# A change to a kernel

A Trainium2 kernel in Tile. Each change is traced through the code before it is run; then its result is given, and at the end why.

## The inputs

From the reference program:

~~~python
D_MODEL = 1024
BATCH = 1
SEQ = 1024
DEPTH = 2
DEC_BATCH = 8
DEC_SEQ = 8
PAST_LEN = 8192
PAGE_SIZE = 128
N_MIXERS = 2
N_CONV_LAYERS = (DEPTH + 1) // 2
N_SSM_LAYERS = DEPTH // 2
CONV_WIDTH = 31
GROUP_SIZE = 16
N_GROUPS = D_MODEL // GROUP_SIZE
STATE_DIM = 64
D_FF = int(math.ceil(8 * D_MODEL / 3 / 256)) * 256
EPS = 1e-6
DT_MIN = 1e-3
DT_MAX = 1e-1
kernel_name = "hybrid_conformer_conv_s5_decoder_step"
~~~

The reference program's inputs, by name, type and shape:

~~~text
x_prompt: float32 [1, 1024, 1024]
x_sample: float32 [8, 8, 1024]
cache_conv: float32 [1, 8, 30, 1024]
state_ssm_re: float32 [1, 8, 64, 64]
state_ssm_im: float32 [1, 8, 64, 64]
norm_mix: float32 [2, 1024]
norm_ffn: float32 [2, 1024]
norm_final: float32 [1024]
conv_w_pw1: float32 [1, 1024, 2048]
conv_b_pw1: float32 [1, 2048]
conv_w_dw: float32 [1, 31, 1024]
conv_b_dw: float32 [1, 1024]
conv_ln_g: float32 [1, 1024]
conv_ln_b: float32 [1, 1024]
conv_w_pw2: float32 [1, 1024, 1024]
ssm_lam_re: float32 [1, 64, 64]
ssm_lam_im: float32 [1, 64, 64]
ssm_log_dt: float32 [1, 64]
ssm_b_re: float32 [1, 64, 64, 16]
ssm_b_im: float32 [1, 64, 64, 16]
ssm_c_re: float32 [1, 64, 16, 64]
ssm_c_im: float32 [1, 64, 16, 64]
ssm_d: float32 [1, 1024]
ssm_w_glu: float32 [1, 1024, 2048]
ssm_b_glu: float32 [1, 2048]
ffn_w_gate: float32 [2, 1024, 2816]
ffn_w_up: float32 [2, 1024, 2816]
ffn_w_down: float32 [2, 2816, 1024]
~~~

## The kernel

This version passes the check below. Parts that the changes do not touch are left out, as marked.

~~~python
import math
from contextlib import ExitStack, contextmanager
import concourse.bass as bass
import concourse.tile as tile
from concourse import mybir
from concourse._compat import with_exitstack
F32 = mybir.dt.float32
F32R = mybir.dt.float32r
I32 = mybir.dt.int32
AF = mybir.ActivationFunctionType
ALU = mybir.AluOpType
P = 128
D = 1024
NFB = D // P
SEQ = 1024
NB, NS = 8, 8
L = 8
NCK = SEQ // L
NCOL = NB + NCK
NT = L * NCOL
DFF = 2816
NFF = DFF // P
W = 31
HIST = W - 1
WIN = HIST + NS
NM = 5
PADC = NM - 1
YLAG = 2
LAG = 2
G, C, PS = 64, 16, 64
GF = P // C
GU = GF // 2
NU = G // GU
TU = (0, 2)
NLV = 7
EPS = 1e-6
TB = 68
CH = ((0, 408), (408, 408), (816, 272))
HT, QT = NT // 2, NT // 4
NPR, NKP = NFF // 2, NFB // 2
K_GM0, K_GF0, K_GM1, K_GF1, K_GFIN = 0, 8, 16, 24, 32
K_B1V, K_B1G, K_BDW, K_LNG, K_LNB, K_BGV, K_BGG = 40, 48, 56, 64, 72, 80, 88
K_TAP = 96
K_DREP = K_TAP + NFB * W
K_GREP = K_DREP + G
K_MC = K_GREP + G
K_MJ = K_MC + C
K_SIG = K_MJ + L
K_KR, K_KI = K_SIG + 1, K_SIG + 2
K_ID = K_SIG + 4
K_RJ = K_ID + P
NK = K_RJ + P + L
@with_exitstack
def decoder_kernel(ctx: ExitStack, tc: tile.TileContext, A):
    nc = tc.nc
    V, S, PE, GP, SP = nc.vector, nc.scalar, nc.tensor, nc.gpsimd, nc.sync
    cpool = ctx.enter_context(tc.tile_pool(name="cpool", bufs=1))
    spool = ctx.enter_context(tc.tile_pool(name="spool", bufs=2))
    wpool = ctx.enter_context(tc.tile_pool(name="wpool", bufs=3))
    bpool = ctx.enter_context(tc.tile_pool(name="bpool", bufs=32))
    psum = ctx.enter_context(tc.tile_pool(name="psum", bufs=6, space=bass.MemoryType.PSUM))
    paux = ctx.enter_context(tc.tile_pool(name="paux", bufs=2, space=bass.MemoryType.PSUM))
    dram = ctx.enter_context(tc.tile_pool(name="dram", bufs=1, space=bass.MemoryType.DRAM))
    cst = cpool.tile([P, NK], F32, name="cst")
    ident = cst[:, K_ID : K_ID + P]
    ones = cpool.tile([P, P], F32, name="ones")
    GP.memset(ones, 1.0)
    def big(name, dt=F32):
        return bpool.tile([P, NT], dt, tag="big", name=name)
    def claim(t):
        GP.memset(t[:, :1], 0.0)
    @contextmanager
    def later(n):
        at = tc.cur_priority
        tc.cur_priority = at + n
        yield
        tc.cur_priority = at
    def col(k, i=0):
        return cst[:, k + i : k + i + 1]
    def mm_bank(name):
        return psum.tile([P, 512], F32, tag="mm", name=name)
    def aux_bank(name):
        return paux.tile([P, 512], F32, tag="aux", name=name)
    def banks(name):
        return [mm_bank(f"{name}_{i}") for i in range(3)]
    def fetch_weight(src, name):
        w = wpool.tile([P, D], F32, tag="w", name=name, bufs=3)
        SP.dma_start(w, src)
        return w, name
    def split_weight(w, name):
        wh = wpool.tile([P, D], F32R, tag="wg", name=f"{name}h", bufs=6)
        S.activation(wh, w, AF.Copy)
        wl = wpool.tile([P, D], F32R, tag="wg", name=f"{name}l", bufs=6)
        V.tensor_sub(wl, w, wh.bitcast(F32))
        return wh, wl
    def load_weight(src, name):
        return split_weight(*fetch_weight(src, name))
    def product(ps, w, wcols, x, first, last, chunks=range(len(CH))):
        wh, wl = w[0][:, wcols], w[1][:, wcols]
        for i, (a, b) in enumerate(((wh, x[0]), (wh, x[1]), (wl, x[0]))):
            for c in chunks:
                o, n = CH[c]
                PE.matmul(ps[c][:, :n], a, b[:, o : o + n], start=first and i == 0, stop=last and i == 2)
    def kcols(k):
        return slice(k * P, (k + 1) * P)
    def split_scaled(x, gain, name):
        h = big(f"{name}h", F32R)
        S.activation(h, x, AF.Copy, scale=gain)
        lo = big(f"{name}l", F32R)
        V.scalar_tensor_tensor(lo, x, gain, h.bitcast(F32), op0=ALU.mult, op1=ALU.subtract)
        return h, lo
    def split(x, name):
        h = big(f"{name}h", F32R)
        S.activation(h, x, AF.Copy)
        lo = big(f"{name}l", F32R)
        V.tensor_sub(lo, x, h.bitcast(F32))
        return h, lo
    def feature_sum(accs, o, n, scale, add, name):
        nb = n // TB
        ps = aux_bank(f"{name}ps")
        for c in range(nb):
            b = o + c * TB
            for i, acc in enumerate(accs):
                PE.matmul(
                    ps[:TB, c : c + 1], acc[:, b : b + TB], ones[:, 0:1], start=i == 0, stop=i == len(accs) - 1
                )
        s = spool.tile([TB, nb], F32, tag="st", name=f"{name}s", bufs=8)
        V.tensor_scalar(s, ps[:TB, :nb], scale, add, op0=ALU.mult, op1=ALU.add)
        return s
    def inv_sqrt(s, name, E=V, between=lambda: None):
        sh = list(s.shape)
        q, t = [spool.tile(sh, F32, tag="st", name=f"{name}{i}", bufs=8) for i in "qt"]
        V.tensor_scalar(q.bitcast(I32), s.bitcast(I32), -0.5, float(0x5F3759DF), op0=ALU.mult, op1=ALU.add)
        for _ in range(3):
# ... lines 135 to 144 left out
        return q
    def diagonal(q, o, n, name, place=big, E=V):
        dg = place(f"{name}dg")
        nb = n // TB
        E.tensor_mul(
            dg[:TB, :n].rearrange("p (c t) -> p c t", t=TB),
            ident[:TB, :TB].unsqueeze(1).to_broadcast([TB, nb, TB]),
            q[:, :nb].unsqueeze(2).to_broadcast([TB, nb, TB]),
        )
        return dg
    def spread(q, out, o, n, name, place=big, at=0):
        dg = diagonal(q, o, n, name, place)
        for i, (co, cn) in enumerate(CH):
            if o <= co < o + n:
                ps = aux_bank(f"{name}p{i}")
                PE.matmul(ps[:, :cn], ones[:TB], dg[:TB, co - o : co - o + cn], start=True, stop=True)
                S.activation(out[:, co - at : co - at + cn], ps[:, :cn], AF.Copy)
    def spread_steps(q, ps, o, n, name, E):
        dg = diagonal(q, o, n, name, E=E)
        for j in range(o // NCOL, (o + n) // NCOL):
            PE.matmul(
                ps[:, :NCOL],
                cst[:TB, K_RJ + L - j : K_RJ + L - j + P],
                dg[:TB, j * NCOL - o : (j + 1) * NCOL - o],
                start=o == HT and j == o // NCOL,
                stop=o == QT and j == (o + n) // NCOL - 1,
            )
    class SquareSum:
        def __init__(self, name, piece=big, pool=lambda fb, o: False):
            self.name, self.piece, self.pool, self.k = name, piece, pool, 0
            self.acc, self.begun = None, set()
        def add(self, x, fb, o=0, n=NT):
            c = slice(o, o + n)
            E = GP if self.pool(fb, o) else V
            if self.acc is None:
                self.acc = big(f"{self.name}acc")
            acc = self.acc[:, c]
            if o not in self.begun:
                self.begun.add(o)
                S.activation(acc, x[:, c], AF.Square)
            else:
                self.k += 1
                t = self.piece(f"{self.name}sq{self.k}")
                S.activation(t[:, :n], x[:, c], AF.Square)
                E.tensor_add(acc, acc, t[:, :n])
        def inv(self, o, n, E=V):
            nm = f"{self.name}_{o}"
            return inv_sqrt(feature_sum([self.acc], o, n, 1.0 / D, EPS, nm), nm, E)
# ... lines 193 to 195 left out
    for fb in range(NFB):
# ... lines 197 to 202 left out
    for fb in range(NFB):
# ... lines 204 to 206 left out
    ss = SquareSum("r0")
    for fb in range(NFB):
        ss.add(xt[fb], fb)
    q = ss.inv(0, NT)
    rs = big("rs")
    spread(q, rs, 0, NT, "rs")
    prev = cpool.tile([TB, NT // TB], F32, name="prev")
    V.tensor_copy(prev, q)
    ssm = {}
    def ssm_parameters():
# ... lines 217 to 222 left out
        def small(keep=False, w=1):
            if keep:
                n[0] += 1
                return cpool.tile(cp, F32, name=f"sk{n[0]}")
            place = next(p for p in scratch if p[1] + w <= NT // G)
            t, o = place
            place[1] = o + w
            return t[:, o * G : (o + w) * G]
# ... lines 231 to 257 left out
        V.tensor_scalar(q, q, magic, None, op0=ALU.subtract)
# ... lines 259 to 272 left out
        V.tensor_scalar(fh, fh, 768.0, None, op0=ALU.subtract)
# ... lines 274 to 276 left out
        zc = cpool.tile([P, NLV, G], F32, name="zc")
        zs = cpool.tile([P, NLV, G], F32, name="zs")
# ... lines 279 to 282 left out
        V.tensor_scalar(tq, tr, magic, None, op0=ALU.add)
        V.tensor_scalar(tq, tq, magic, None, op0=ALU.subtract)
# ... lines 285 to 288 left out
        V.tensor_scalar(tq, tr, magic, None, op0=ALU.add)
        V.tensor_scalar(tq, tq, magic, None, op0=ALU.subtract)
# ... lines 291 to 307 left out
        V.tensor_scalar(zsf, zsf, col(K_SIG), None, op0=ALU.mult)
# ... lines 309 to 312 left out
        V.tensor_scalar(nr, ar, 1.0, None, op0=ALU.subtract)
# ... lines 314 to 325 left out
        V.tensor_scalar(t1, cfi, col(K_KI), None, op0=ALU.mult)
        V.scalar_tensor_tensor(kcr, cfr, col(K_KR), t1, op0=ALU.mult, op1=ALU.add)
        V.tensor_scalar(t1, cfr, col(K_KI), None, op0=ALU.mult)
        V.scalar_tensor_tensor(kci, cfi, col(K_KR), t1, op0=ALU.mult, op1=ALU.subtract)
        def cmul(outr, outi, xr, xi):
            V.tensor_mul(t1, xr, ar)
            V.tensor_mul(t2, xi, ai)
            V.tensor_sub(outr, t1, t2)
            V.tensor_mul(t1, xr, ai)
            V.tensor_mul(t2, xi, ar)
            V.tensor_add(outi, t1, t2)
        Ar = cpool.tile([P, G, L + 1], F32, name="Ar")
        Ai = cpool.tile([P, G, L + 1], F32, name="Ai")
# ... lines 339 to 352 left out
        ed = dram.tile([2, C, L, G, P], F32, name="edup")
        ssm.update(Ar=Ar, Ai=Ai, m8=m8, zc=zc, zs=zs, kcr=kcr, kci=kci, p8=p8, q8=q8, e=e, et=et, ed=ed)
        for nm in ("v1", "w1", "tt", "tc", "ts"):
            ssm[nm] = [dram.tile([P, D], F32, name=f"st_{nm}{fb}") for fb in range(NFB)]
    def transpose_powers():
        e, et = ssm["e"], ssm["et"]
        for b in range(2):
            ps = aux_bank(f"et{b}")
            for j in range(4):
                jj = b * 4 + j
                PE.transpose(ps[:, j * P : (j + 1) * P], e[:, jj * P : (jj + 1) * P], ident)
            S.activation(et[:, b * 512 : (b + 1) * 512], ps, AF.Copy)
    def replicate_powers(c0, n):
        et, ed = ssm["et"], ssm["ed"]
        for c in range(c0, c0 + n):
            for r in range(2):
                S.dma_start(
                    ed[r, c].rearrange("j g h -> g j h"),
                    et[r * G : (r + 1) * G, : L * P].rearrange("g (j h) -> g j h", h=P),
                )
    def ssm_tables(pool, u):
        fb, half = u // 2, u % 2
# ... lines 375 to 377 left out
        def buf():
            n[0] += 1
            if pool is None:
                return big(f"b{u}_{n[0]}")[:, :576]
            return pool.tile([P, 576], F32, tag="b", name=f"b{u}_{n[0]}", bufs=5)
        def keep(t, kind):
            SP.dma_start(ssm[kind][fb][:, half * 512 : (half + 1) * 512], t[:, :512])
# ... lines 385 to 389 left out
        bw = bv[:, :512].rearrange("p (r g q) -> p r g q", r=2, q=PS)
        yield
        sb = [P, 2, GU, PS]
        V.tensor_mul(bw, bw, cst[:, K_GREP + g0 : K_GREP + g0 + GU].unsqueeze(1).unsqueeze(3).to_broadcast(sb))
# ... lines 394 to 402 left out
        else:
            bc = pool.tile([P, 5, GU, C], F32, tag="bc", name=f"bc{u}", bufs=1)
            xb = pool.tile([P, 3, GU, C], F32, tag="xb", name=f"xb{u}", bufs=1)
# ... lines 406 to 421 left out
        V.tensor_mul(x0, x0, bc[:, 4])
        xr = buf()
        S.activation(
            xr[:, :512].rearrange("p (g c j) -> p g c j", c=C, j=L),
            x0.unsqueeze(3).to_broadcast([P, GU, C, L]),
            AF.Copy,
        )
        yield
        ps = aux_bank(f"kr{u}")
        for g in range(GU):
            PE.matmul(ps[:, g * P : (g + 1) * P], xr[:, g * P : (g + 1) * P], wev[:, g, :, :L], start=True, stop=True)
        V.tensor_mul(
            dd,
# ... lines 435 to 442 left out
        V.tensor_scalar(tv, kv, col(K_MJ, 0), None, op0=ALU.mult)
# ... lines 444 to 448 left out
    def rotations(fb):
        gs = slice(fb * GF, (fb + 1) * GF)
        tcos, tsin, t1 = [big(f"rot{fb}_{i}") for i in range(3)]
        cv, sv, tmp = [t[:, :D].rearrange("p (g n) -> p g n", n=NCK) for t in (tcos, tsin, t1)]
        GP.tensor_copy(cv[:, :, 0], ssm["zc"][:, 0, gs])
        GP.tensor_copy(sv[:, :, 0], ssm["zs"][:, 0, gs])
        for lv in range(NLV):
            k = 1 << lv
# ... lines 457 to 461 left out
            ta = tmp[:, :, :k]
            GP.tensor_mul(c1, c0, ck)
            GP.tensor_mul(ta, s0, sk)
            GP.tensor_sub(c1, c1, ta)
            GP.tensor_mul(s1, s0, ck)
            GP.tensor_mul(ta, c0, sk)
            GP.tensor_add(s1, s1, ta)
        SP.dma_start(ssm["tc"][fb], tcos[:, :D])
        SP.dma_start(ssm["ts"][fb], tsin[:, :D])
    ASUM = {
# ... lines 472 to 479 left out
    BSUM = {
# ... lines 481 to 488 left out
    def operand(out, n, spec, get, E, temp):
        x = get(spec[0])
        if len(spec) > 1:
            t = temp()
            (E.tensor_add if spec[2] > 0 else E.tensor_sub)(t, x, get(spec[1]))
            x = t
        S.activation(out[:, :n], x, AF.Copy)
        V.tensor_sub(out[:, n : 2 * n], x, out[:, :n].bitcast(F32))
    def halfprod(ps, a, ac, an, b, first, last, subs=(0, 1), at=0):
        for i, (ah, bh) in enumerate(((0, 0), (0, 1), (1, 0))):
            for s in subs:
                bo = bh * HT + s * QT
                mm = PE.matmul(
                    ps[s - at][:, :QT],
                    a[:, ah * an + ac : ah * an + ac + P],
                    b[:, bo : bo + QT],
                    start=first and i == 0,
                    stop=last and i == 2,
                )
        return mm
    xd = [[dram.tile([P, NT], F32, name=f"xd{i}_{fb}") for fb in range(NFB)] for i in range(2)]
    td = [[dram.tile([P, 2, NT], F32, name=f"td{i}_{q}") for q in range(NPR)] for i in range(2)]
    class Mixed:
        def __init__(self, layer, gain, name, scale, pool):
            self.layer, self.gain, self.name, self.scale, self.pool = layer, gain, name, scale, pool
            self.k, self.xs, self.b, self.ratio = 0, [], {}, None
            self.ss = SquareSum(name, self.temp, lambda fb, o: fb < NFB - 2)
        def temp(self, nm=""):
            self.k += 1
            return self.pool.tile([P, HT], F32, tag="tmp", name=f"{self.name}t{self.k}", bufs=2)
        def feed(self, fb):
            x = xt[fb]
            SP.dma_start(xd[self.layer][fb], x)
            t = x if fb < NFB - 2 else big(f"{self.name}xs{fb}")
            squares = lambda: [self.ss.add(x, fb, o, HT) for o in (0, HT)]
            if t is x:
                squares()
            V.scalar_tensor_tensor(t, x, col(self.gain, fb), self.scale, op0=ALU.mult, op1=ALU.mult)
            self.xs.append(t)
            if fb % 2 and fb < NFB - 1:
                self.combine(4, fb // 2)
            if t is not x:
                squares()
        def combine(self, i, p):
            def get(w):
                return self.xs[2 * p + int(w[0]) - 1][:, (int(w[1]) - 1) * HT : int(w[1]) * HT]
            self.b[i, p] = big(f"{self.name}b{i}_{p}", F32R)
            operand(self.b[i, p], HT, BSUM[i], get, V if p == NKP - 1 or p % 2 and i != 4 else GP, self.temp)
        def some(self, i):
            for p in range(NKP):
                if (i, p) not in self.b:
                    self.combine(i, p)
        def before(self, i):
            if i == 4:
                self.some(4)
                self.some(2)
        def after(self, i, last):
            if i == 4:
                self.some(3)
                self.sums_after = last
            elif i == 2:
                with tc.issue_after(self.sums_after.ins):
                    q = self.ss.inv(0, NT)
                t = spool.tile([TB, NT // TB], F32, tag="st", name=f"{self.name}ratio", bufs=8)
                V.reciprocal(t, prev)
                V.tensor_mul(q, q, t)
                self.ratio = big(f"{self.name}r")
                with tc.issue_after(last.ins):
                    spread(q, self.ratio, 0, NT, f"{self.name}r")
                self.some(5)
# ... lines 559 to 561 left out
    def ffn_up(layer, name, mixed, tp, extra=None):
# ... lines 563 to 572 left out
        def seven(kind, q, c, done, first=False):
            raw = {}
            nm = f"{name}{kind}{q}"
            for k, h in enumerate((("11", "22"), ("21", "12"))):
                w = wpool.tile([P, D], F32, tag="w", name=f"{nm}_{k}", bufs=3)
                SP.dma_start(w, A[kind][layer, q, :, k * D : (k + 1) * D])
                for i, b in enumerate(h):
                    raw[b] = w[:, i * 512 : (i + 1) * 512]
            for i, share in shares.items():
                g = wpool.tile([P, D], F32R, tag="wg", name=f"{nm}a{i}", bufs=6)
                operand(g, 512, ASUM[i], raw.get, GP, lambda: tp.tile([P, 512], F32, tag="ws", name=f"{nm}s{i}", bufs=2))
                ps = [mm_bank(f"{nm}m{i}_{s}") for s in range(2)]
                if first:
                    mixed.before(i)
                for p in range(NKP):
                    mm = halfprod(ps, g, p * P, 512, comb[i, p], p == 0, p == NKP - 1)
                if first:
                    mixed.after(i, mm)
                for w, sign, begin, last in share:
                    for s in range(2):
                        t, m = c[w][:, s * QT : (s + 1) * QT], ps[s][:, :QT]
                        if begin:
                            S.activation(t, m, AF.Copy, scale=float(sign))
                        else:
                            (V.tensor_add if sign > 0 else V.tensor_sub)(t, t, m)
                    if last:
                        done(w)
        for q in range(NPR):
            t0, t1 = big(f"{name}t{q}_0"), big(f"{name}t{q}_1")
            c = {"11": t0[:, :HT], "12": t0[:, HT:], "21": t1[:, :HT], "22": t1[:, HT:]}
            def gated(w):
                o = (int(w[1]) - 1) * HT
                r = mixed.ratio[:, o : o + HT]
                GP.tensor_mul(c[w], c[w], r)
                S.activation(c[w], c[w], AF.Silu)
                GP.tensor_mul(c[w], c[w], r)
            seven("gate", q, c, gated, q == 0)
            if extra is not None:
                extra(2 * q)
            t = big(f"{name}u{q}")
            u = {"21": t[:, :HT], "12": t[:, HT:]}
            u.update({w: mixed.temp() for w in ("11", "22")})
            def product(w):
                (V if w[0] == "1" else GP).tensor_mul(c[w], c[w], u[w])
            seven("up", q, u, product)
            SP.dma_start(td[layer][q][:, 0], t0)
# ... lines 619 to 621 left out
    def ffn_down(layer, name, on_chunk, on_block, before_last, tp):
        order = (2, 4, 6, 1, 3, 5, 7)
        into = {
            4: (("21", 1), ("11", 1)),
            2: (("21", 1), ("22", -1)),
            6: (("22", 1),),
            1: (("11", 1), ("22", 1)),
            3: (("12", 1), ("22", 1)),
            5: (("12", 1), ("11", -1)),
            7: (("11", 1),),
        }
        NJ = NFB // 2
        kept = {}
        def raw(side, w, p, i):
            pp = p // 2
            key = (side, w, pp, i if side == "b" and w in ("12", "21") else 0)
            n = 512 if side == "a" else HT
            if key not in kept:
                t = kept[key] = big(f"{name}{side}{w}_{pp}_{i}")
                m = min(2, NPR - 2 * pp)
                if side == "a":
                    k = ("11", "22", "21", "12").index(w)
                    SP.dma_start(
                        t[:, : m * n].rearrange("p (t c) -> p t c", t=m),
                        A["down"][layer, k, 2 * pp : 2 * pp + m].rearrange("t p c -> p t c"),
                    )
                else:
                    for e in range(m):
                        par, o = int(w[0]) - 1, (int(w[1]) - 1) * HT
                        SP.dma_start(t[:, e * n : (e + 1) * n], td[layer][2 * pp + e][:, par, o : o + HT])
            return kept[key][:, (p % 2) * n : (p % 2 + 1) * n]
        def operands(i, p, ahead=False):
            if ahead and p >= 6:
                ga = big(f"{name}da{i}_{p}", F32R)
            else:
                ga = wpool.tile([P, D], F32R, tag="wg", name=f"{name}da{i}_{p}", bufs=6)
            if ahead and p >= 3:
                gb = big(f"{name}db{i}_{p}", F32R)
            else:
                gb = tp.tile([P, NT], F32R, tag="bg", name=f"{name}db{i}_{p}", bufs=3)
            nm = f"{name}d{i}_{p}"
            operand(
                ga, 512, ASUM[i], lambda w: raw("a", w, p, i), GP,
                lambda: tp.tile([P, 512], F32, tag="ws", name=f"{nm}s", bufs=2),
            )
            operand(
                gb, HT, BSUM[i], lambda w: raw("b", w, p, i), V,
                lambda: tp.tile([P, HT], F32, tag="bs", name=f"{nm}t", bufs=2),
            )
            return ga, gb
        def quarter(j, w):
            o = (int(w[1]) - 1) * HT
            return xr[2 * j + int(w[0]) - 1][:, o : o + HT]
        def collect(i, j, bank, s):
            for w, sign in into[i]:
                c = quarter(j, w)[:, s * QT : (s + 1) * QT]
                (V.tensor_add if sign > 0 else V.tensor_sub)(c, c, bank[:, :QT])
        def piece(nm):
            return tp.tile([P, HT], F32, tag="bs", name=nm, bufs=2)
        ss = SquareSum(f"{name}n", piece)
        def done(j, w, o=None, n=HT):
            fb = 2 * j + int(w[0]) - 1
            o = (int(w[1]) - 1) * HT if o is None else o
            if on_block is not None:
                on_block(fb, o, n)
            return fb, o
        xr = []
        for i in order[:-1]:
            ps = []
            for j in range(NJ):
                bank = mm_bank if j < 3 else aux_bank
                ps.append([bank(f"{name}d{i}_{j}_{s}") for s in range(2)])
            groups = [(0, 1)] + [(p,) for p in range(2, NPR - 2)] + [(NPR - 2, NPR - 1)]
            for g in groups:
                ops = [operands(i, p) for p in g]
                for j in range(NJ):
                    for p, (ga, gb) in zip(g, ops):
                        halfprod(ps[j], ga, j * P, 512, gb, p == 0, p == NPR - 1)
            if not xr:
                for fb in range(NFB):
                    xr.append(big(f"{name}xr{fb}"))
                    SP.dma_start(xr[fb], xd[layer][fb])
                xt[:] = xr
            for j in range(NJ):
                for s in range(2):
                    collect(i, j, ps[j][s], s)
                if i == 4:
                    done(j, "21")
                if i == 3:
                    fb, o = done(j, "22")
                    ss.add(xr[fb], fb, o, HT)
                if i == 5:
                    fb, o = done(j, "12")
                    ss.add(xr[fb], fb, o, HT)
        for j in range(NJ):
            for s in range(2):
                ss.add(xr[2 * j + 1], 2 * j + 1, s * QT, QT)
        if before_last is not None:
            before_last()
        i = order[-1]
        after = iter(())
        ops = []
        def chunk(o):
            nonlocal after
            before, after = after, on_chunk(ss, o, QT)
            for _ in before:
                pass
        chunk(HT)
        chunk(HT + QT)
        for s in range(2):
            bank = [mm_bank(f"{name}d{i}_{j}_{s}") for j in range(NJ)]
            if s == 0:
                for p in range(NPR):
                    ops.append(operands(i, p, True))
                    for j in range(NJ):
                        halfprod([bank[j]], ops[p][0], j * P, 512, ops[p][1], p == 0, p == NPR - 1, (s,), s)
                    next(after, None)
            for j in range(NJ):
                if s == 1:
                    for p in range(NPR):
                        halfprod([bank[j]], ops[p][0], j * P, 512, ops[p][1], p == 0, p == NPR - 1, (s,), s)
                    next(after, None)
                collect(i, j, bank[j], s)
                fb, o = done(j, "11", s * QT, QT)
                ss.add(xr[fb], fb, o, QT)
            chunk(s * QT)
        for _ in after:
            pass
    yt = []
    with tc.tile_pool(name="conv", bufs=2) as cv:
        def pointwise(fb):
            if fb == 0:
                wv, wg = first_w
            else:
                wv = load_weight(A["pw1"][fb], f"pv{fb}")
                wg = load_weight(A["pw1"][NFB + fb], f"pg{fb}")
            pv, pg = banks(f"pv{fb}"), banks(f"pg{fb}")
            if fb == 0:
                for k in range(NFB):
                    product(pv, wv, kcols(k), xn[k], k == 0, k == NFB - 1)
                    product(pg, wg, kcols(k), xn[k], k == 0, k == NFB - 1)
            else:
                for p, w in ((pv, wv), (pg, wg)):
                    for k in range(NFB):
                        product(p, w, kcols(k), xn[k], k == 0, k == NFB - 1)
            v, sg = big(f"v{fb}"), big(f"sg{fb}")
            for p, (o, n) in zip(pv, CH):
                V.tensor_mul(v[:, o : o + n], p[:, :n], rs[:, o : o + n])
            for p, (o, n) in zip(pg, CH):
                V.tensor_mul(sg[:, o : o + n], p[:, :n], rs[:, o : o + n])
            S.activation(sg, sg, AF.Sigmoid, bias=col(K_B1G, fb))
            V.scalar_tensor_tensor(v, v, col(K_B1V, fb), sg, op0=ALU.add, op1=ALU.mult)
            return v
        def toeplitz(wr, fb, q):
            shp = [P, 2 * NM, C, L]
            t = cv.tile(shp, F32, tag="tz", name=f"tz{fb}_{q}", bufs=3)
            (V if fb >= NFB - 2 and q % 2 else GP).tensor_mul(
                t,
                wr[:, q * 2 * NM : (q + 1) * 2 * NM].unsqueeze(2).to_broadcast(shp),
                cst[:, K_MC : K_MC + C].unsqueeze(1).unsqueeze(3).to_broadcast(shp),
            )
            return t
        def relayout(fb, v):
            f0 = slice(fb * P, (fb + 1) * P)
            vj = v.rearrange("p (j n) -> p j n", n=NCOL)
            vs = dram.tile([P, L, NCK], F32, name=f"vs{fb}")
            SP.dma_start(vs, vj[:, :, NB:])
            u = big(f"u{fb}")
            uv = u[:, : GF * (PADC + NCK)].rearrange("p (g n) -> p g n", g=GF)
            GP.memset(uv[:, :, :PADC], 0.0)
            SP.dma_start(uv[:, :, PADC:], vs.rearrange("(g c) j n -> (c j) g n", g=GF))
            tail = cv.tile([P, L, 4], F32, tag="tail", name=f"tail{fb}")
            V.tensor_copy(tail, vj[:, :, NCOL - 4 :])
            SP.dma_start(A["vtail"][f0], tail)
            win = cv.tile([P, NB, WIN], F32, tag="win", name=f"win{fb}")
# ... lines 797 to 806 left out
            wr = cv.tile([P, GF * NM, L], F32, tag="wr", name=f"wr{fb}")
            SP.dma_start(wr, A["wrep"][fb])
            return uv, wr, y
        def depthwise(fb, uv, wr, y):
            yu = big(f"yu{fb}")
            yuv = yu[:, : GF * NCK].rearrange("p (g n) -> p g n", g=GF)
            ys = dram.tile([P, L, NCK], F32, name=f"ys{fb}")
# ... lines 814 to 853 left out
        def deviations(fb):
            V.scalar_tensor_tensor(yt[fb], yt[fb], col(K_BDW, fb), ln["c"], op0=ALU.add, op1=ALU.subtract)
            if fb == 0:
                S.activation(ln["q"], yt[fb], AF.Square)
            else:
                t = big(f"lnd{fb}")
                S.activation(t, yt[fb], AF.Square)
                V.tensor_add(ln["q"], ln["q"], t)
        staged, ln = [], {}
        silu = spool.tile([P, 1], F32, tag="silu", name="silu", bufs=1)
        GP.memset(silu, 0.0)
        for fb in range(NFB + LAG):
            if fb == 1:
                with later(400):
                    ssm_parameters()
            if 2 <= fb < 4:
# ... lines 870 to 872 left out
            if fb < NFB:
                staged.append(relayout(fb, pointwise(fb)))
            if 2 <= fb < NFB:
                rotations(fb - 2)
            if fb >= LAG:
                k = fb - LAG
                evac = depthwise(k, *staged[k])
                yt.append(staged[k][2])
                if k > 0:
                    with tc.issue_after(evac.ins):
                        moments(k - 1)
    with tc.tile_pool(name="lnp", bufs=2) as lp:
        def chunk_tile(tag, name, bufs=2):
            return lp.tile([P, CH[0][1]], F32, tag=tag, name=name, bufs=bufs)
# ... lines 887 to 896 left out
        def sums(o, n):
            nb = n // TB
            ps = aux_bank(f"ln{o}")
            for i, x in enumerate((ln["s"], ln["q"])):
                for k in range(nb):
                    at = i * nb + k
                    b = o + k * TB
                    mm = PE.matmul(ps[:TB, at : at + 1], x[:, b : b + TB], ones[:, 0:1], start=True, stop=True)
                    if o > 0 or i + k > 0:
                        tc.keep_in_program_order(mm)
            var, sm = [lp.tile([TB, nb], F32, tag="ls", name=f"ls{o}_{i}", bufs=6) for i in range(2)]
            V.tensor_scalar(sm, ps[:TB, :nb], 1.0 / D, None, op0=ALU.mult)
            V.tensor_scalar(var, ps[:TB, nb : 2 * nb], 1.0 / D, EPS, op0=ALU.mult, op1=ALU.add)
            return var, sm
        def scales(o, n, var, sm, between):
            sq = lp.tile(list(sm.shape), F32, tag="lm", name=f"lm{o}", bufs=2)
            V.tensor_mul(sq, sm, sm)
            V.tensor_sub(var, var, sq)
            between()
            q = inv_sqrt(var, f"lv{o}", between=between)
            V.tensor_mul(sm, sm, q)
            out = []
            for nm, t in (("r", q), ("m", sm)):
                out.append(chunk_tile(f"ln{nm}", f"ln{nm}{o}", 2))
                spread(t, out[-1], o, n, f"l{nm}{o}", lambda x: chunk_tile("dg", x), o)
            return out
        yn = [(big(f"n{fb}h", F32R), big(f"n{fb}l", F32R)) for fb in range(NFB)]
        def apply(o, n, lr, lm):
            c = slice(o, o + n)
            def low(fb):
                h, lo = yn[fb]
                V.tensor_sub(lo[:, c], yt[fb][:, c], h[:, c].bitcast(F32))
            last = [None, None]
            for fb in range(NFB):
                y = yt[fb][:, c]
                if fb > 1:
                    with tc.issue_after(last[fb % 2].ins):
                        V.tensor_mul(y, y, lr[:, :n])
                else:
                    V.tensor_mul(y, y, lr[:, :n])
                last[fb % 2] = V.tensor_sub(y, y, lm[:, :n])
                S.activation(y, y, AF.Silu, bias=col(K_LNB, fb), scale=col(K_LNG, fb))
                S.activation(yn[fb][0][:, c], y, AF.Copy)
                if fb > 0:
                    low(fb - 1)
                yield
            low(NFB - 1)
        work = iter(())
        stats = [sums(o, n) for o, n in CH]
        for (o, n), st in zip(CH, stats):
            pair = scales(o, n, *st, lambda: next(work, None))
            for _ in work:
                pass
            work = apply(o, n, *pair)
        for _ in work:
            pass
    xt = []
    with ExitStack() as st:
        mix, tp, tab = [st.enter_context(tc.tile_pool(name=nm, bufs=2)) for nm in ("mix0", "up0", "tab")]
        ahead = 3
        p2w = [load_weight(A["pw2"][fb], f"pw2_{fb}") for fb in range(ahead)]
        p2p = [[None] * len(CH) for _ in range(ahead)]
        for ci in range(len(CH)):
            for fb in range(ahead):
                p2p[fb][ci] = mm_bank(f"p2_{fb}_{ci}")
            for k in range(NFB):
                for fb in range(ahead):
                    product(p2p[fb], p2w[fb], kcols(k), yn[k], k == 0, k == NFB - 1, (ci,))
            if ci == 0:
                for fb in range(NFB):
                    xt.append(big(f"xr{fb}"))
                    SP.dma_start(xt[fb], A["xT"][fb * P : (fb + 1) * P])
            for fb in range(ahead):
                o, n = CH[ci]
                V.tensor_add(xt[fb][:, o : o + n], xt[fb][:, o : o + n], p2p[fb][ci][:, :n])
        scale0 = big("scale0")
        spread(prev, scale0, 0, NT, "scale0")
        mixed = Mixed(0, K_GF0, "f0", scale0, mix)
        for fb in range(ahead):
            mixed.feed(fb)
        for fb in range(ahead, NFB):
            t = xt[fb]
            w = load_weight(A["pw2"][fb], f"pw2_{fb}")
# ... lines 980 to 984 left out
            mixed.feed(fb)
            if fb < ahead + 2:
                rotations(NFB - 2 + fb - ahead)
            if fb == ahead:
                for u in range(TU[0], TU[1]):
                    with later(1000):
                        for _ in ssm_tables(tab, u):
                            pass
        def tables(f):
            if f < NU - TU[1]:
                for _ in ssm_tables(tab, f + TU[1]):
                    pass
        ffn_up(0, "f0", mixed, tp, tables)
    stash = {}
    def load_stash(fb):
        stash[fb] = {}
        for nm in ("v1", "w1", "tt", "tc", "ts"):
            if fb >= 3 and nm in ("tc", "ts"):
                t = wpool.tile([P, D], F32, tag="wg", name=f"ld_{nm}{fb}", bufs=6)
            else:
                t = big(f"ld_{nm}{fb}")
            SP.dma_start(t[:, :D], ssm[nm][fb])
            stash[fb][nm] = t
    hs = [dram.tile([P, L, NCOL], F32, name=f"hs{fb}") for fb in range(NFB)]
    rsu = cpool.tile([P, NCOL], F32, name="rsu")
    step_ps = []
    def store_x(fb, o, n):
        js = slice(o // NCOL, (o + n) // NCOL)
        SP.dma_start(hs[fb][:, js], xt[fb][:, o : o + n].rearrange("p (j n) -> p j n", n=NCOL))
    def step_scales(ss, o, n):
        E = V if o == QT else GP
        q = ss.inv(o, n, E)
        V.tensor_copy(prev[:, o // TB : (o + n) // TB], q)
        yield
        yield
        if not step_ps:
            step_ps.append(aux_bank("steps"))
        spread_steps(q, step_ps[0], o, n, f"steps{o}", E)
    with tc.tile_pool(name="down0", bufs=2) as tp:
        ffn_down(0, "f0", step_scales, store_x, lambda: load_stash(0), tp)
    yn = []
    su = {}
    def load_u(fb):
        su[fb] = big(f"su{fb}").rearrange("p (g n) -> p g n", g=GF)
        return SP.dma_start(su[fb], hs[fb].rearrange("(g c) j n -> (c j) g n", g=GF))
    with tc.tile_pool(name="ssm", bufs=6) as sm:
        s0 = sm.tile([P, G, NB], F32, tag="s0", name="s0", bufs=1)
        pend = sm.tile([P, G, NB], F32, tag="pend", name="pend", bufs=1)
        fc = sm.tile([P, G], F32, tag="fc", name="fc", bufs=1)
        fs = sm.tile([P, G], F32, tag="fs", name="fs", bufs=1)
        def swapped(fb):
            if fb == 0:
                for h in range(2):
                    x = su[fb][:, h * GU : (h + 1) * GU]
                    V.tensor_mul(x, x, step_ps[0][:, :NCOL].unsqueeze(1).to_broadcast([P, GU, NCOL]))
                V.tensor_copy(rsu, step_ps[0][:, :NCOL])
            else:
                GP.tensor_mul(su[fb], su[fb], rsu.unsqueeze(1).to_broadcast([P, GF, NCOL]))
            st = stash[fb]
            v1 = st["v1"][:, :D].rearrange("p (g h q) -> p g h q", h=2, q=PS)
            v1s = big(f"v1s{fb}")
            v1x = v1s[:, :D].rearrange("p (g h q) -> p g h q", h=2, q=PS)
# ... lines 1047 to 1053 left out
        def state_inputs(fb, hf):
            st, uv = stash[fb], su[fb]
            pst = aux_bank(f"pq{fb}_{hf}")
            p1 = [mm_bank(f"p1_{fb}_{hf}_{pr}") for pr in range(2)]
            halves[fb, hf] = p1, pst
            for k in range(GU):
                gl = hf * GU + k
                p1v = p1[k // 2][:, : 2 * NCOL].rearrange("p (g n) -> p g n", g=2)
                PE.matmul(
                    p1v[:, k % 2], st["v1v"][:, gl].rearrange("p h q -> p (h q)"), uv[:, gl], start=True, stop=True
                )
                PE.matmul(
                    pst[:, k * NCK : (k + 1) * NCK],
                    st["v1x"][:, gl].rearrange("p h q -> p (h q)"),
                    uv[:, gl, NB:],
                    start=True,
                    stop=True,
                )
        def states(fb, hf):
# ... lines 1073 to 1079 left out
            rot, rt, cw = [sm.tile([P, 576], F32, tag="r", name=f"r{fb}_{hf}_{i}") for i in range(3)]
# ... lines 1081 to 1108 left out
            halves[fb, hf] = cwv, swv
        def outputs(fb, hf, yu):
            st, uv = stash[fb], su[fb]
            cwv, swv = halves.pop((fb, hf))
            for pr in range(2):
                py = (mm_bank if pr == 0 else aux_bank)(f"py{fb}_{hf}_{pr}")
                pyv = py[:, : 2 * NCOL].rearrange("p (g n) -> p g n", g=2)
                for i in range(2):
                    k = pr * 2 + i
                    gl = hf * GU + k
                    gc = slice(gl * P, (gl + 1) * P)
                    PE.matmul(pyv[:, i], st["tt"][:, gc], uv[:, gl], start=True, stop=False)
                    PE.matmul(pyv[:, i], st["w1"][:, gc], cwv[:, k, :NCOL], start=False, stop=False)
                    PE.matmul(pyv[:, i], st["w1s"][:, gc], swv[:, k, :NCOL], start=False, stop=True)
                gl = hf * GU + pr * 2
                S.activation(yu[:, gl * NCOL : (gl + 2) * NCOL], py[:, : 2 * NCOL], AF.Gelu_apprx_tanh)
        gs = [dram.tile([P, L, NCOL], F32, name=f"gs{fb}") for fb in range(NFB)]
        def store_y(fb, yu):
            S.dma_start(gs[fb].rearrange("(g c) i n -> (c i) g n", g=GF), yu.rearrange("p (g n) -> p g n", g=GF))
        def load_y(fb):
            y = big(f"sy{fb}")
            SP.dma_start(y.rearrange("p (j n) -> p j n", j=L), gs[fb])
            return y
        def halved(fb, y):
            h, lo = big(f"g{fb}h", F32R), big(f"g{fb}l", F32R)
            S.activation(h, y, AF.Copy)
            GP.tensor_sub(lo, y, h.bitcast(F32))
            return h, lo
        first = load_u(0)
        swapped(0)
        with tc.issue_after(first.ins):
            load_stash(1)
            load_u(1)
# ... lines 1142 to 1147 left out
        for fb in range(NFB):
# ... lines 1149 to 1154 left out
            for hf in range(2):
# ... lines 1156 to 1158 left out
                elif fb + 1 < NFB:
                    state_inputs(fb + 1, 0)
                outputs(fb, hf, yu)
            store_y(fb, yu)
            if fb + 2 < NFB:
                swapped(fb + 2)
            if fb > 0:
                yn.append(halved(fb - 1, y))
            if fb >= YLAG:
                product(pg0, wg0, kcols(fb - YLAG), yn[fb - YLAG], fb == YLAG, False)
        yn.append(halved(NFB - 1, load_y(NFB - 1)))
        fx = sm.tile([P, G], F32, tag="fx", name="fx", bufs=1)
        for i in range(2):
# ... lines 1172 to 1174 left out
        s0x = sm.tile([P, G, NB], F32, tag="s0x", name="s0x", bufs=1)
# ... lines 1176 to 1182 left out
    with ExitStack() as st:
        mix, tp = [st.enter_context(tc.tile_pool(name=nm, bufs=2)) for nm in ("mix1", "up1")]
        xt = []
        for fb in range(NFB):
            t = big(f"xg{fb}")
            SP.dma_start(t, hs[fb].rearrange("p j n -> p (j n)"))
            xt.append(t)
            wv = load_weight(A["glu"][fb], f"gv{fb}")
            if fb == 0:
                wg, pg, done = wg0, pg0, NFB - YLAG
            else:
                wg, pg, done = load_weight(A["glu"][NFB + fb], f"gg{fb}"), banks(f"gg{fb}"), 0
            pv = banks(f"gv{fb}")
            for k in range(done):
                if fb == 0:
                    product(pv, wv, kcols(k), yn[k], k == 0, False)
                else:
                    product(pg, wg, kcols(k), yn[k], k == 0, k == NFB - 1)
            for k in range(done, NFB):
                product(pg, wg, kcols(k), yn[k], k == 0, k == NFB - 1)
            for k in range(done if fb == 0 else 0, NFB):
                product(pv, wv, kcols(k), yn[k], k == 0, k == NFB - 1)
            sg = big(f"gs_{fb}")
            for p, (o, n) in zip(pg, CH):
                S.activation(sg[:, o : o + n], p[:, :n], AF.Sigmoid, bias=col(K_BGG, fb))
            for p, (o, n) in zip(pv, CH):
                V.scalar_tensor_tensor(
                    sg[:, o : o + n], p[:, :n], col(K_BGV, fb), sg[:, o : o + n], op0=ALU.add, op1=ALU.mult
                )
            V.tensor_add(xt[fb], xt[fb], sg)
            if fb == 0:
                scale1 = big("scale1")
                spread(prev, scale1, 0, NT, "scale1")
                mixed = Mixed(1, K_GF1, "f1", scale1, mix)
            mixed.feed(fb)
        ffn_up(1, "f1", mixed, tp)
    def finish(ss, o, n):
        q = ss.inv(o, n)
        yield
        def place(nm):
            return fin.tile([P, HT], F32, tag="bs", name=nm, bufs=2)
        dg = diagonal(q, o, n, f"fin{o}", place)
        ps = aux_bank(f"fin{o}")
        PE.matmul(ps[:, :n], ones[:TB], dg[:TB, :n], start=True, stop=True)
        rs = place(f"fin{o}r")
        S.activation(rs[:, :n], ps[:, :n], AF.Copy)
        share = {HT: 4, HT + QT: 4, 0: 2}.get(o, 1)
        w = 2 if o == QT else 4
        yield
        for fb0 in range(0, NFB, w):
            y = big(f"o{fb0}_{o}")[:, : w * n].rearrange("p (f n) -> p f n", f=w)
            for k in range(w):
                fb = fb0 + k
                if fb < share:
                    tc.keep_in_program_order(
                        S.activation(y[:, k], xt[fb][:, o : o + n], AF.Copy, scale=col(K_GFIN, fb))
                    )
                    GP.tensor_mul(y[:, k], y[:, k], rs[:, :n])
                else:
                    V.scalar_tensor_tensor(
                        y[:, k], xt[fb][:, o : o + n], col(K_GFIN, fb), rs[:, :n], op0=ALU.mult, op1=ALU.mult
                    )
            out = A["yT"][fb0 * P : (fb0 + w) * P, o : o + n].rearrange("(f p) n -> p f n", p=P)
            SP.dma_start(out, y)
            yield
    with tc.tile_pool(name="down1", bufs=2) as fin:
        ffn_down(1, "f1", finish, None, None, fin)
_OUT = {
    "yT": (D, NT),
    "vtail": (D, L, 4),
    "vwin": (D, NB, WIN),
    "stp": (P, G),
    "sts": (P, G, NB),
}
def _layout(i):
# ... lines 1258 to 1263 left out
    def blocks(w):
        k, n = w.shape
        return w.reshape(k // P, P, n // P, P).transpose(2, 1, 0, 3).reshape(n // P, P, k)
# ... lines 1267 to 1270 left out
    def paired(w):
        w = w.reshape(-1, 2, P, w.shape[1] // (2 * P), 2, P)
        return [w[:, k, :, :, m] for m, k in quarters]
    def up(w):
        return np.stack([q.transpose(2, 1, 0, 3) for q in paired(w)], axis=2).reshape(NPR, P, 4 * NKP * P)
    a["gate"] = np.stack([up(w) for w in i["ffn_w_gate"]])
    a["up"] = np.stack([up(w) for w in i["ffn_w_up"]])
    a["down"] = np.stack([np.stack(paired(w)).reshape(4, NPR, P, D // 2) for w in i["ffn_w_down"]])
    def feat(v):
        return v.reshape(-1, P).T
# ... lines 1281 to 1297 left out
    def per_channel(v):
        return np.repeat(v.reshape(G, C).T, L, axis=0)
# ... lines 1300 to 1317 left out
    def states(v):
        return np.concatenate([v.T, v.T], axis=0)
# ... lines 1320 to 1332 left out
def _unlayout(r, cache):
    import numpy as np
    y = r["yT"].reshape(D, L, NCOL)
    y_sample = y[:, :, :NB].transpose(2, 1, 0)
    y_prompt = y[:, :, NB:].transpose(2, 1, 0).reshape(1, SEQ, D)
    tail = r["vtail"].transpose(2, 1, 0).reshape(4 * L, D)[4 * L - HIST :]
    win = r["vwin"].transpose(1, 2, 0)[:, NS:]
    stp = r["stp"].reshape(2, PS, G).transpose(0, 2, 1)
    sts = r["sts"].reshape(2, PS, G, NB).transpose(0, 3, 2, 1)
    out = (y_prompt, y_sample, tail[None, None], win[None], stp[0][None, None], stp[1][None, None], sts[0][None], sts[1][None])
    return tuple(np.ascontiguousarray(o) for o in out)
def kernel(**inputs):
# ... lines 1345 to 1349 left out
    arrays = _layout({k: _np.asarray(v) for k, v in inputs.items()})
    nc = _bacc.Bacc("TRN2", target_bir_lowering=False, num_devices=1)
    aps = {}
    for k, v in arrays.items():
        aps[k] = nc.dram_tensor(f"in_{k}", v.shape, _mybir.dt.from_np(v.dtype), kind="ExternalInput").ap()
    for k, shape in _OUT.items():
        aps[k] = nc.dram_tensor(f"out_{k}", shape, F32, kind="ExternalOutput").ap()
    with _tile.TileContext(nc, schedule_with_timeline_sim=True) as tc:
        decoder_kernel(tc, aps)
    r = _run(nc, [{f"in_{k}": v for k, v in arrays.items()}], core_ids=[0])
# ... lines 1360 to 1362 left out
~~~

## The check

Each version is built for the chip and then run in the instruction-level simulator with its race detector on. The run must end, and the outputs must be finite and agree with the reference within bounds. A version can fail by a data race, a semaphore race, a deadlock, NaN or inf, wrong values, a read of memory that it has not written, or a refusal by the build. The simulator fills memory that was never written with NaN and refuses most reads of bytes that still belong to an earlier tile. Tile gives a tile its slot at its first write; tiles of one tag take their slots in the order in which the code first writes them, while other ready work may be reordered; a deadlock over slots is found when the kernel is built.

## Change 1, to the kernel above

~~~diff
--- before.py
+++ after.py
@@ -650,12 +650,13 @@
                         par, o = int(w[0]) - 1, (int(w[1]) - 1) * HT
                         SP.dma_start(t[:, e * n : (e + 1) * n], td[layer][2 * pp + e][:, par, o : o + HT])
             return kept[key][:, (p % 2) * n : (p % 2 + 1) * n]
-        def operands(i, p, ahead=False):
-            if ahead and p >= 6:
+        def operands(i, p):
+            last = i == order[-1]
+            if last and p > 2:
                 ga = big(f"{name}da{i}_{p}", F32R)
             else:
                 ga = wpool.tile([P, D], F32R, tag="wg", name=f"{name}da{i}_{p}", bufs=6)
-            if ahead and p >= 3:
+            if last and p < NPR - 3:
                 gb = big(f"{name}db{i}_{p}", F32R)
             else:
                 gb = tp.tile([P, NT], F32R, tag="bg", name=f"{name}db{i}_{p}", bufs=3)
@@ -678,14 +679,14 @@
                 (V.tensor_add if sign > 0 else V.tensor_sub)(c, c, bank[:, :QT])
         def piece(nm):
             return tp.tile([P, HT], F32, tag="bs", name=nm, bufs=2)
-        ss = SquareSum(f"{name}n", piece)
+        ss = SquareSum(f"{name}n", piece, lambda fb, o: o >= HT or fb % 2)
         def done(j, w, o=None, n=HT):
             fb = 2 * j + int(w[0]) - 1
             o = (int(w[1]) - 1) * HT if o is None else o
             if on_block is not None:
                 on_block(fb, o, n)
             return fb, o
-        xr = []
+        xr, early = [], []
         for i in order[:-1]:
             ps = []
             for j in range(NJ):
@@ -697,6 +698,8 @@
                 for j in range(NJ):
                     for p, (ga, gb) in zip(g, ops):
                         halfprod(ps[j], ga, j * P, 512, gb, p == 0, p == NPR - 1)
+                if i == order[-2] and g[0] >= 5:
+                    early.append(operands(order[-1], len(early)))
             if not xr:
                 for fb in range(NFB):
                     xr.append(big(f"{name}xr{fb}"))
@@ -719,34 +722,50 @@
         if before_last is not None:
             before_last()
         i = order[-1]
-        after = iter(())
-        ops = []
-        def chunk(o):
-            nonlocal after
-            before, after = after, on_chunk(ss, o, QT)
-            for _ in before:
+        ops = early
+        gens = []
+        def follow(k, mm):
+            with tc.issue_after(mm.ins):
+                next(gens[k], None)
+        def begin(o, mm):
+            gens.append(on_chunk(ss, o, QT))
+            follow(-1, mm)
+        def outputs(k):
+            for _ in gens[k]:
                 pass
-        chunk(HT)
-        chunk(HT + QT)
-        for s in range(2):
-            bank = [mm_bank(f"{name}d{i}_{j}_{s}") for j in range(NJ)]
-            if s == 0:
-                for p in range(NPR):
-                    ops.append(operands(i, p, True))
-                    for j in range(NJ):
-                        halfprod([bank[j]], ops[p][0], j * P, 512, ops[p][1], p == 0, p == NPR - 1, (s,), s)
-                    next(after, None)
+        bank = [mm_bank(f"{name}d{i}_{j}_0") for j in range(NJ)]
+        for p in range(NPR):
+            if p >= len(ops):
+                ops.append(operands(i, p))
             for j in range(NJ):
-                if s == 1:
-                    for p in range(NPR):
-                        halfprod([bank[j]], ops[p][0], j * P, 512, ops[p][1], p == 0, p == NPR - 1, (s,), s)
-                    next(after, None)
-                collect(i, j, bank[j], s)
-                fb, o = done(j, "11", s * QT, QT)
-                ss.add(xr[fb], fb, o, QT)
-            chunk(s * QT)
-        for _ in after:
-            pass
+                mm = halfprod([bank[j]], ops[p][0], j * P, 512, ops[p][1], p == 0, p == NPR - 1, (0,))
+            if p in (5, 6):
+                begin(HT + (p - 5) * QT, mm)
+            if p in (8, 9):
+                follow(p - 8, mm)
+        def end(j, s):
+            collect(i, j, bank[j], s)
+            fb, o = done(j, "11", s * QT, QT)
+            ss.add(xr[fb], fb, o, QT)
+        for j in range(NJ):
+            end(j, 0)
+        bank = [mm_bank(f"{name}d{i}_{j}_1") for j in range(NJ)]
+        for j in range(NJ):
+            for p in range(NPR):
+                mm = halfprod([bank[j]], ops[p][0], j * P, 512, ops[p][1], p == 0, p == NPR - 1, (1,), 1)
+            if j < NJ - 1:
+                end(j, 1)
+            if j == 0:
+                begin(0, mm)
+                outputs(0)
+            if j == 1:
+                follow(2, mm)
+                outputs(1)
+            if j == 2:
+                outputs(2)
+        end(NJ - 1, 1)
+        begin(QT, mm)
+        outputs(3)
     yt = []
     with tc.tile_pool(name="conv", bufs=2) as cv:
         def pointwise(fb):
@@ -1015,7 +1034,6 @@
         E = V if o == QT else GP
         q = ss.inv(o, n, E)
         V.tensor_copy(prev[:, o // TB : (o + n) // TB], q)
-        yield
         yield
         if not step_ps:
             step_ps.append(aux_bank("steps"))
~~~

### Trace

1. The diff, hunk by hunk.
 - `operands` loses `ahead`. For the last product, `ga` goes to `big` at p > 2 and `gb` goes to `big` at p < NPR-3 = 8; the rest stay in `wg` (6 slots) and `bg` (3 slots).
 - `ss` gets a pool predicate, which moves some `tensor_add` calls to GP.
 - `early` collects last-product operands during product 5 (`order[-2]`).
 - The last product is rewritten: `gens`, `follow`, `begin`, `outputs`, `end`, a bank list per half, and `issue_after` around the generator steps.
 - `step_scales` loses one `yield`.

2. Early indices. NPR = 11, so the groups are (0,1), (2)..(8), (9,10). `g[0] >= 5` holds for 5, 6, 7, 8 and 9, so `len(early)` gives p = 0..4. The later loop `if p >= len(ops)` appends p = 5..10. Each index is made once, and `kept` keys carry i for b12/b21. The indexing closes.

3. `wg` slots. Early 0, 1 and 2 hold three of the six to the end. Product 5 still needs p = 8, 9 and 10 after early 2, and the (9,10) group needs two at once, so three free slots suffice. Tag `bg` gets p = 8, 9 and 10 of the last product, three tiles in three slots. Neither tag blocks.

4. PSUM. First half: `halfprod([bank[j]], ..., (0,))` has at = 0, so `ps[0]`. Second half: subs (1,), at = 1, again `ps[0]`. Four `mm` banks, then four more. Two are free at once, and the other two come after `end(0,0)` and `end(1,0)` have collected their banks, which the code writes first. start/stop stay p == 0 / p == 10. This closes.

5. GP in SquareSum. `E.tensor_add(acc, acc, t)` has all operands in SBUF (`big` and `bs`), so GP is legal. `acc` slices carry tile dependencies. In `collect`, V still reads PSUM. This closes.

6. `step_scales`. The first `next` runs `inv` and the copy to `prev`; the second runs `spread_steps`. Order of second steps: HT at p = 8, HT+QT at p = 9, 0 at j = 1, QT in `outputs(3)`. `start` is at o == HT and `stop` at o == QT, so the accumulation group keeps its first and last member. `step_ps` holds one `aux` bank and the sums use the other. This closes.

7. Does a chunk begin only after its data is complete? Columns from HT up belong to quarters 12 and 22, finished by product 5 and by 3 (22) before it, with their squares added. `begin(HT)` at p = 5 is therefore sound. `begin(0)` at j == 0 follows all four `end(j, 0)`, and `begin(QT)` follows `end(3, 1)`. The values close.

8. `big` slots. ASUM and BSUM are left out, so the exact residency of raw tiles cannot be formed. The change holds 8 `ga` + 8 `gb` = 16 tiles at the end, where the old code held 5 + 8 = 13, and seven of them already before `load_stash(0)` takes five more. In the same stretch early operands let the first two raw pairs go. The pressure rises, but the printed lines do not decide it.

9. Tag `bs`, pool `fin` in layer 1. Both `piece` and `finish`'s `place` use `tag="bs"` with `bufs=2`, as does the `gb` operand's temporary. `finish` now stands in the generators as follows:
 - first `next`: `q = ss.inv(o, n)`;
 - second `next`: `dg` written, the matmul, `rs` written, then `yield`;
 - the rest: the `y` blocks, which read `rs`.
 Question: how many `rs` tiles live at once?

10. Run it. At p = 8, `follow(0, mm)` writes dg0 (slot A) and rs0 (slot B). dg0 is released after its matmul. rs0 is read only by `outputs(0)`. At p = 9, `follow(1, mm)` writes dg1 (slot A); its matmul ends and frees A; rs1 takes A. Now rs0 and rs1 hold both slots. rs0's readers are in `outputs(0)`, written after `begin(0, mm)` in the second half at j == 0; rs1's are in `outputs(1)` at j == 1.

11. What wants `bs` before that? `end(j, 0)` calls `ss.add(xr[fb], fb, 0, QT)`. Is 0 already in `begun`? The loop before the last product added o = 0 and o = QT for the odd blocks, so the `else` arm runs: `t = self.piece(...)`, then `S.activation(t[:, :n], x[:, c], AF.Square)`. Four such tiles precede `outputs(0)` in the code, and a two-term `gb` at p = 10 would want one too. Each needs a slot that only rs0's or rs1's readers free.

12. Could the scheduler lift the readers of rs0 above these squares? For o == HT, `share` is 4, so blocks 0..3 use `tc.keep_in_program_order(S.activation(y[:, k], ...))` followed by `GP.tensor_mul(y[:, k], y[:, k], rs[:, :n])`. The first Activation copy is pinned behind the Activation instruction written last before it, a square into `piece`. The square waits for a `bs` slot; the slot waits for rs0's last reader; that reader waits for the pinned copy; the copy waits for the square. For rs1, o == HT+QT also has share 4, so its readers are pinned the same way and do not free slot A either. The cycle is closed without any timing.

13. Comparison with the removed code. There `chunk(HT + QT)` drained the HT generator wholly before the last product, and the HT+QT generator was stepped during s == 0 by `next(after, None)` once per p and drained by `chunk(0)`. With NPR = 11 steps (two setup, then two y blocks at w = 4), its `rs` was finished around p = 4, before any `end`-style `ss.add`. At most one `rs` was held, which left one slot for `piece` and the temporaries. The change parks two across the squares.

14. Layer 0 uses `step_scales`, whose `diagonal` takes `big` and holds no `bs`, so this cycle is layer 1's only.

15. Weighing. Indices, banks, accumulation flags and values hold up. The two-slot `bs` tag is fully held by rs0 and rs1 while earlier-written squares need it and the releasing reads are pinned behind those squares. The heavier `big` load in layer 0 is a second possible block of the same kind. A slot deadlock found at build is the forecast.

Verdict before the run: it deadlocks (chance of passing: 8 in 100).

### Result

The version deadlocked.

~~~text
DeadlockException: Deadlock detected!
Tile f1d7_2_1_24790 (needed by I-24923, InstMatmult from kernel.py::501) is waiting for a slot of tag 'mm' of pool 'psum' (bufs=6); all of that tag's slots are held by f1d7_0_0_24518, f1d7_0_1_24788, f1d7_1_0_24519, f1d7_1_1_24789, f1d7_2_0_24520, f1d7_3_0_24521.
Tile f1d7_10t_24756 (needed by I-24757, InstTensorTensor from kernel.py::493) is waiting for a slot of tag 'bs' of pool 'down1' (bufs=2); all of that tag's slots are held by fin544r_24718, fin816r_24746.
If the tiles on a line above must be live at the same time, raise bufs= for their tag or give some of them another tag.
  line 1375, in kernel: with _tile.TileContext(nc, schedule_with_timeline_sim=True) as tc:
~~~

## Trying a fix

Steps 10 and 11 found it: fin544r and fin816r, the parked `rs` tiles, hold both `bs` slots, and f1d7_10t is the p = 10 temporary. The `mm` line follows from that. A repair must park `rs` elsewhere; tag `w` stands idle in `ffn_down`.

~~~diff
--- before.py
+++ after.py
@@ -1243,5 +1243,5 @@
         ps = aux_bank(f"fin{o}")
         PE.matmul(ps[:, :n], ones[:TB], dg[:TB, :n], start=True, stop=True)
-        rs = place(f"fin{o}r")
+        rs = wpool.tile([P, D], F32, tag="w", name=f"fin{o}r", bufs=3)
         S.activation(rs[:, :n], ps[:, :n], AF.Copy)
         share = {HT: 4, HT + QT: 4, 0: 2}.get(o, 1)
~~~

The `bs` tag keeps only `dg`, squares and operand temporaries, none of which waits for `outputs`. At most two `rs` tiles are parked at once, against three `w` slots whose weights were last read in `ffn_up`. No tag grows, so SBUF stays as it was. What remains is a hidden block in `big`: xr, the sum and sixteen operands make 25 of 32 slots, which leaves seven for the `y` tiles. A pass is likely. Chance of passing: 84 in 100.

The patched version passed the check.

The run confirms the cure: off `bs`, the parked `rs` tiles block nothing, and the check passes with the change's order kept. It gives up no part of the change; it only takes slots of tag `w`. Parking `rs` elsewhere is one repair and not, as the try says, the only one: the message itself offers more `bufs`, and draining one generator before p = 10 would also free a slot. Neither was tried. The pass also shows that the hidden block in `big` of which the try speaks is not there. Whether the squares alone would have blocked was not tested, and the patched version was not run on a chip.

## Why change 1 failed

A tile that a paused generator will read later holds its slot until that read is written and done. Tiles of the same tag that the code writes before the read must therefore fit in the slots left over, unless the scheduler can run the read ahead of them. It cannot where the read itself waits for work that needs one of those tiles. Here the last reads of `rs` wait for Activation copies under `keep_in_program_order`. The Activation instruction written last before the first of those copies is the square of `end(0, 1)`, which follows the second-half product and so needs the `gb` made from the p = 10 temporary.

The earlier kernel drained the HT generator before the last product and stepped the next one through its reads by p = 3. At most one factor was parked, and the temporaries kept a slot.

On a chip. The build stops while the instructions are being ordered, so no program exists and nothing reaches a chip.

The trace in hindsight. Steps 9 and 10 decided it: two parked `rs` tiles in a tag of two slots. Step 11 undercounts the squares before `outputs(0)`: it gives the four of `end(j, 0)`, and `end(0, 1)` makes a fifth. Steps 12 and 15 make the squares the waiter for the slot; the message names the p = 10 temporary, written before them, which step 11 mentioned only in passing. Step 12 also rests on the name `keep_in_program_order`, whose body is not printed, and the two-term `BSUM[7]` is left out but shown by the message. Step 8's open doubt over `big` is settled: the patched version keeps the same 16 operand placements and builds.

To carry over. When generator steps are moved apart so that several chunks are begun before any is drained, count the tiles the paused generators hold together against the `bufs` of their tag. Then look for any other tile of that tag written before the draining reads, and ask whether those reads can run without it.
